# A change to a kernel

A Trainium2 kernel in raw Bass. Each change is traced through the code before it is run; then its result is given, and at the end why.

## The inputs

From the reference program:

~~~python
D_MODEL = 1024
BATCH = 1
SEQ = 1024
DEPTH = 1
ATTN_HEADS = 8
KV_HEADS = 2
Q_PER_KV = ATTN_HEADS // KV_HEADS
HEAD_DIM = 64
D_ATTN = ATTN_HEADS * HEAD_DIM
D_KV = KV_HEADS * HEAD_DIM
WINDOW = 128
BLOCK = 128
NUM_BUCKETS = 32
MAX_DISTANCE = 128
D_SSM = 512
SSM_GROUP = 16
N_SSM_GROUPS = D_SSM // SSM_GROUP
SSM_STATE = 64
N_DIRS = 2
N_BRANCHES = 2
EPS = 1e-6
NEG_INF = -1e30
D_IN = D_ATTN + 2 * D_KV + D_ATTN + 2 * D_SSM + N_BRANCHES * D_MODEL
SPLITS = (D_ATTN,
          D_ATTN + D_KV,
          D_ATTN + 2 * D_KV,
          2 * D_ATTN + 2 * D_KV,
          2 * D_ATTN + 2 * D_KV + D_SSM,
          2 * D_ATTN + 2 * D_KV + 2 * D_SSM)
GRID_W = 64
CTX_LEN = 256
D_RWKV = 512
D_CONV = 512
RWKV_HEAD = 64
RWKV_HEADS = D_RWKV // RWKV_HEAD
CONV_WIDTH = 3
LORA_W = 64
LORA_A = 64
LORA_G = 128
N_EXPERTS = 16
EC_CAPACITY = 2
D_EXPERT = 1024
NORM_EPS = 1e-6
GN_EPS = 64e-5
RWKV_COLS = 3 * D_RWKV + LORA_W + LORA_A + LORA_G
CONV_COLS = 3 * D_CONV
def setup_inputs(seed=0):
    out = dict(first_inputs(seed))
    for name, value in second_inputs(seed + 1).items():
        if name != "x":
            out[name + "_2"] = value
    return out
def setup_inputs(seed=0):
    import zlib
    import numpy as np
    out = dict(_drawn_inputs(seed))
    spreads = {}
    factors = {'norm_gain': 8.0,
     'b_gate': 8.0,
     'attn_sink': 8.0,
     'rel_bias_table': 2.845,
     'ssm_a_re': 64.0,
     'ssm_a_im': 40.56,
     'ssm_log_dt': 40.432,
     'ssm_b_re': 54.728,
     'ssm_b_im': 53.576,
     'ssm_c_re': 53.4,
     'ssm_c_im': 53.264,
     'b_glu': 8.0,
     'ctx_2': 16.882,
     'c_ctx_2': 23.427,
     'norm1_g_2': 5.202,
     'norm2_g_2': 35.408,
     'w_lora_up_2': 64.0,
     'a0_2': 2.703,
     'k_k_2': 43.808,
     'k_a_2': 4.899,
     'gn_g_2': 180.909,
     'gn_b_2': 200.0,
     'final_g_2': 7.427,
     'w0_2': 3.311}
    for name, (base, spread) in spreads.items():
        noise = np.random.default_rng([zlib.crc32(name.encode()), seed]).standard_normal(out[name].shape)
        drawn = base * np.exp(spread * noise) if base else spread * noise
        out[name] = __import__('jax').numpy.asarray(drawn.astype(out[name].dtype))
    for name, factor in factors.items():
        out[name] = (out[name] * factor).astype(out[name].dtype)
    return out
~~~

## The kernel

This version passes the check below. Parts that the changes do not touch are left out, as marked.

~~~python
import concourse.bass as bass
from concourse import mybir
from concourse.alu_op_type import AluOpType as ALU
from contextlib import ExitStack
from itertools import product
f32 = mybir.dt.float32
u32 = mybir.dt.uint32
f32r = mybir.dt.float32r
ACT = mybir.ActivationFunctionType
AX = mybir.AxisListType
ds = bass.ds
P = 128
S = 1024
D = 1024
# ... lines 15 to 27 left out
    def __init__(self, eng, sem, i=0, per=0):
        self.eng, self.sem, self.i, self.per, self.n = eng, sem, i, per, 0
# ... lines 30 to 39 left out
def hold(eng, passed):
    eng.sem_inc(passed, 1)
# ... lines 42 to 60 left out
    def sem(self, name):
        self.sems.append(self.nc.alloc_semaphore(f"{self.name}_{name}"))
        return self.sems[-1]
# ... lines 64 to 82 left out
def project_main(nc, T, I, parts, pj, rot, kept):
# ... lines 84 to 87 left out
    with Phase(nc, "pr") as ph:
# ... lines 89 to 102 left out
        vst = pj[:, 12:14, :]
        bin_ = late[:, 0:2 * NQ * GC].rearrange("p (r q c) -> p r q c", r=2, c=GC)
        tmp = late[:, 2048:2048 + 1152]
# ... lines 106 to 112 left out
        summed, evacuated = [q["summed0"], q["summed1"]], [q["evacuated0"], q["evacuated1"]]
# ... lines 114 to 122 left out
        with nc.Block() as block:
# ... lines 124 to 222 left out
            def _(dve):
# ... lines 224 to 311 left out
                def outputs(a):
                    dg = slice(a * DG, (a + 1) * DG)
                    w = [[up[:, r, a * DG:a * DG + GP, :], up[:, r, a * DG + GP:(a + 1) * DG, ::-1]] for r in range(2)]
                    tv = tmp.rearrange("p (d t c) -> p d t c", t=CT + 1, c=GC)
                    c = [spread(cin[:, r, dg], 2, CT + 1) for r in range(2)]
                    if a:
                        dve.wait_ge(q["kern"], a)
                        dve.wait_ge(q["ca_stored"], 16 * a)
                    for i, d in enumerate(sides):
                        me.mark(V.tensor_tensor(ca[:, 0, d], c[0][:, d], spread(w[0][i], 3, GC), ALU.mult))
                        me.mark(V.tensor_tensor(tv[:, d], c[1][:, d], spread(w[1][i], 3, GC), ALU.mult))
                    me.wait()
                    me.step(V.tensor_tensor(ca[:, 0], ca[:, 0], tv, ALU.subtract))
                    for i, d in enumerate(sides):
                        me.mark(V.tensor_tensor(ca[:, 1, d], c[0][:, d], spread(w[1][i], 3, GC), ALU.mult))
                        me.mark(V.tensor_tensor(tv[:, d], c[1][:, d], spread(w[0][i], 3, GC), ALU.mult))
                    me.wait()
                    V.scalar_tensor_tensor(ca[:, 1], ca[:, 1], -1.0, tv, ALU.mult, ALU.subtract).then_inc(q["ca_ready"], 1)
                    dve.wait_ge(q["ca_ready"], a + 1)
# ... lines 331 to 553 left out
def s5(nc, T, uc, I, yT, pj, rot, kept, branch):
    DG = 2 * GP
    W = 2 * DG * NCH
    with Phase(nc, "s5") as ph:
# ... lines 558 to 591 left out
        with nc.Block() as block:
            @block.sync
            def _(sp):
# ... lines 595 to 598 left out
                def outputs(a):
                    if a:
                        sp.wait_ge(q["y_done"], a)
                    sp.dma_start(ca[:], kept.ca[a]).then_inc(q["c_loaded"], 16)
                    for s in range(CT):
                        sp.dma_start(wi[s * GC:(s + 1) * GC, :, :, :], kept.taps[a, :, :, CT - 1 - s:2 * CT - 1 - s, :]).then_inc(q["c_loaded"], 16)
# ... lines 605 to 646 left out
            def _(act):
# ... lines 648 to 660 left out
                def outputs(a):
                    act.wait_ge(q["y_done"], a + 1)
                    if a:
                        act.wait_ge(q["y_back"], a)
                    to = yg[:].rearrange("p t (g b) c -> p b g t c", b=2)
                    for b in range(2):
                        nc.scalar.activation(to[:, b], pB[:, b, :].rearrange("p (g t c) -> p g t c", t=CT, c=GC), ACT.Gelu_apprx_tanh).then_inc(q["gelu_done"], 1)
# ... lines 668 to 693 left out
            def _(pe):
# ... lines 695 to 723 left out
                def outputs(a):
                    pe.wait_ge(q["c_loaded"], 16 * (1 + CT) * (a + 1))
                    pe.wait_ge(q["x_ready"], 2 * a + 2)
                    if a:
                        pe.wait_ge(q["y_turned"], 2 * a)
                    for gp in range(GP):
                        out = [pB[:, e, gp * P:(gp + 1) * P] for e in range(2)]
                        for e in range(2):
                            nc.tensor.matmul(out[e], um[:, a % 2, 2 * gp + e, :], wi[:, e * GP + gp].rearrange("p t c -> p (t c)"), start=True, stop=False)
                        for r in range(2):
                            for d in range(2):
                                for e in range(2):
                                    half, dg = slice(e * ST, (e + 1) * ST), d * GP + gp
                                    last = nc.tensor.matmul(out[e], x[half, r, dg, 2 * d:2 * d + NCH], ca[half, r, dg, 1 - d:1 - d + CT, :].rearrange("p t c -> p (t c)"),
                                                            start=False, stop=(r == 1 and d == 1))
                    last.then_inc(q["y_done"], 1)
# ... lines 740 to 807 left out
        w_loaded, summed, sig, gated, done = (ph.sem(n) for n in ("w_loaded", "summed", "sig", "gated", "done"))
# ... lines 809 to 839 left out
def merge(nc, w_dram, bg, hT, pj, merged, branch):
    with Phase(nc, "merge") as ph:
# ... lines 842 to 853 left out
        summed, sig, weighed, done, passed = (ph.sem(n) for n in ("summed", "sig", "weighed", "done", "passed"))
        with nc.Block() as block:
            @block.sync
            def _(sp):
                for b in range(KD):
                    sp.dma_start(merged[:, b, :], branch[b]).then_inc(a_loaded, 16)
                with sp.Fori(0, KD) as b:
# ... lines 861 to 864 left out
                    sp.dma_start(wb[:], w_dram[ds(b, 1), :, 2 * KD + 4:3 * KD].rearrange("o p k f -> (o p) k f")).then_inc(b_loaded, 16)
# ... lines 866 to 899 left out
            def _(act):
                for k in range(KD):
                    nc.scalar.activation(hh[:, k, :], hT[:, k, :], ACT.Copy).then_inc(h_hi, 1)
                with act.Fori(0, KD) as b:
                    for h in range(2):
                        act.wait_ge(summed, 2 * b + h + 1)
                        hold(act, passed)
                        for r in range(2):
                            nc.scalar.activation(sg[:, h, r, :], acc[:, 4 * h + r, :], ACT.Sigmoid,
                                                 bias=bg[:, ds(b + KD * r, 1)]).then_inc(sig, 1)
            @block.vector
            def _(dve):
# ... lines 912 to 916 left out
                with dve.Fori(0, KD) as b:
                    for h in range(2):
                        it = 2 * b + h
                        dve.wait_ge(sig, 2 * it + 2)
                        nc.vector.tensor_tensor(sg[:, h, 0:1, :], merged[:, ds(b, 1), h * 512:(h + 1) * 512], sg[:, h, 0:1, :], ALU.mult).then_inc(weighed, 1)
                        nc.vector.tensor_tensor(sg[:, h, 1, :], acc[:, 4 * h + 2, :], sg[:, h, 1, :], ALU.mult).then_inc(weighed, 1)
                        dve.wait_ge(weighed, 2 * it + 2)
                        nc.vector.tensor_tensor(merged[:, ds(b, 1), h * 512:(h + 1) * 512], sg[:, h, 0:1, :], sg[:, h, 1:2, :], ALU.add).then_inc(done, 1)
def out_norm(nc, name, parts, late, w_dram, split, x_dram, gate, gain, y_dram):
    wh, wl = split
    with Phase(nc, name) as ph:
# ... lines 928 to 930 left out
        sl = ph.sb("sl", [P, 2, KD, P], f32r)
        xt = ph.sb("xt", [P, 2, D])
# ... lines 933 to 943 left out
        with nc.Block() as block:
            @block.sync
            def _(sp):
                for dst, src in late:
                    sp.dma_start(dst, src).then_inc(q["late"], 16)
                for k in range(KD):
# ... lines 950 to 952 left out
                    if k < 2:
                        sp.dma_start(xt[:, k, :], x_dram[k * P:(k + 1) * P, :]).then_inc(x_loaded[k], 16)
                sp.dma_start(row[:], (gate if gate is not None else gain).to_broadcast([P, D])).then_inc(q["row_loaded"], 16)
                for b in range(2, NB):
                    sp.wait_ge(q["added"], b - 1)
                    sp.dma_start(xt[:, b % 2, :], x_dram[b * P:(b + 1) * P, :]).then_inc(x_loaded[b % 2], 16)
# ... lines 959 to 975 left out
            def _(act):
                def put(b):
# ... lines 978 to 980 left out
                    for t, n in parts:
                        nc.scalar.activation(sh[:, b % 2, k:k + n, :], t[:, :, b * P:(b + 1) * P], ACT.Copy).then_inc(q["s_hi"], 1)
# ... lines 983 to 986 left out
                for k in range(KD):
                    act.wait_ge(w_loaded[k % 4], 16 * (k // 4) + 16)
                    nc.scalar.activation(wh[:, k, :], w[:, k % 4, :], ACT.Copy).then_inc(q["w_hi"], 1)
# ... lines 990 to 1004 left out
            def _(dve):
# ... lines 1006 to 1020 left out
                for b in range(NB):
# ... lines 1022 to 1030 left out
                    if gate is not None:
                        nc.vector.tensor_tensor(yb, a, row[:], ALU.mult).then_inc(q["gated"], 1)
                        dve.wait_ge(q["gated"], b + 1)
                        nc.vector.tensor_tensor(yb, yb, xt[:, s, :], ALU.add).then_inc(q["added"], 1)
                        dve.wait_ge(q["added"], b + 1)
                        dve.sem_inc(q["ready"], 1)
                    else:
                        nc.vector.tensor_tensor(yb, a, xt[:, s, :], ALU.add).then_inc(q["added"], 1)
# ... lines 1039 to 1047 left out
def first_norm(nc, T, I, hT, gain, parts, ring, mod_dram):
    with Phase(nc, "n1") as ph:
        xt = ph.sb("xt", [P, 4, D])
# ... lines 1051 to 1066 left out
        with nc.Block() as block:
            @block.sync
            def _(sp):
                def load_x(b):
                    if b >= 4:
                        sp.wait_ge(q["normed"], b - 3)
                    sp.dma_start(xt[:, b % 4, :], I["x"][b * P:(b + 1) * P, :]).then_inc(x_loaded[b % 4], 16)
# ... lines 1074 to 1093 left out
            def _(act):
                def high(b):
                    k = slice(b * P, (b + 1) * P)
                    act.wait_ge(q["scaled"], 2 * b + 2)
                    nc.scalar.activation(parts[0][:, :, k], hT[:, :, k], ACT.Copy).then_inc(q["hi_done"], 1)
# ... lines 1099 to 1103 left out
                for b in range(NB):
# ... lines 1105 to 1107 left out
                    nc.scalar.activation(sq[:, b % 2, :], xt[:, b % 4, :], ACT.Square, accum_out=st[:, 0, b:b + 1]).then_inc(q["summed"], 1)
# ... lines 1109 to 1114 left out
            def _(dve):
# ... lines 1116 to 1129 left out
                for b in range(NB):
# ... lines 1131 to 1139 left out
                    V.tensor_scalar(xn[:, b % 2, :], xt[:, b % 4, :], st[:, 3, b:b + 1], None, ALU.mult).then_inc(q["normed"], 1)
# ... lines 1141 to 1203 left out
CTX = 256
TOK = CTX + S
# ... lines 1206 to 1208 left out
HP = 4
CK = 64
NCK = TOK // CK
CTX_CK = CTX // CK
# ... lines 1213 to 1232 left out
def mixer_norms(nc, T, blocks, parts):
    N = len(blocks)
    with Phase(nc, "n2") as ph:
        xt = ph.sb("xt", [P, 4, D])
# ... lines 1237 to 1244 left out
        with nc.Block() as block:
            @block.sync
            def _(sp):
                for b in range(N):
                    if b >= 4:
                        sp.wait_ge(q["normed"], b - 3)
                    sp.dma_start(xt[:, b % 4, :], blocks[b][0]).then_inc(x_loaded[b % 4], 16)
            @block.scalar
            def _(act):
# ... lines 1254 to 1260 left out
                def high(b):
                    act.wait_ge(q["scaled"], 4 * b + 4)
                    act.wait_ge(q["shifted"], 4 * b + 4)
                    nc.scalar.activation(parts[0][:, :, b * P:(b + 1) * P], val[:, b % 2], ACT.Copy).then_inc(q["hi_done"], 1)
                for b in range(N):
# ... lines 1266 to 1268 left out
                    nc.scalar.activation(sq[:], xt[:, b % 4, :], ACT.Square, accum_out=st[:, 0, b:b + 1]).then_inc(q["summed"], 1)
# ... lines 1270 to 1278 left out
            def _(dve):
# ... lines 1280 to 1291 left out
                for b in range(N):
# ... lines 1293 to 1301 left out
                    V.tensor_scalar(xn[:, b % 2, :], xt[:, b % 4, :], st[:, 3, b:b + 1], None, ALU.mult).then_inc(q["normed"], 1)
# ... lines 1303 to 1317 left out
def mixer_projections(nc, w_conv, w_rwkv, hT, taps, bx_dram, mu, cls, pT):
# ... lines 1319 to 1321 left out
    with Phase(nc, "sp") as ph:
# ... lines 1323 to 1334 left out
        with nc.Block() as block:
# ... lines 1336 to 1359 left out
            def _(pe):
                def product(i, banks, cols):
                    for bank, (a, e) in zip(banks, cols):
                        for k in range(KD):
                            last = split_product(nc, acc[:, bank, 0:e - a], (wh[:, i % 2], wl[:, i % 2]), hT, k, slice(a, e), k == 0, k == KD - 1)
                    last.then_inc(q["summed"], 1)
# ... lines 1366 to 1383 left out
            def _(act):
                flat = lambda m: m.rearrange("p c n -> p (c n)")
                for b in range(NC):
# ... lines 1387 to 1389 left out
                    nc.scalar.activation(bc[:, 1, :], flat(acc[:, 2:4, :]), ACT.Copy).then_inc(q["copied_c"], 1)
# ... lines 1391 to 1393 left out
                    nc.scalar.activation(bc[:, 0, :], flat(acc[:, 0:2, :]), ACT.Copy).then_inc(q["copied_b"], 1)
                for j in range(RW_N):
# ... lines 1396 to 1399 left out
                    nc.scalar.activation(raw[:, s, 0:CTX], acc[:, 3 * s, 0:CTX], ACT.Copy).then_inc(q["copied"], 1)
                    nc.scalar.activation(raw[:, s, CTX:TOK], flat(acc[:, 3 * s + 1:3 * s + 3, :]), ACT.Copy).then_inc(q["copied"], 1)
# ... lines 1402 to 1446 left out
def rwkv_prepare(nc, T, I, pT, nkk, asum, ac_dram, bonus_dram):
# ... lines 1448 to 1451 left out
    with Phase(nc, "rp") as ph:
# ... lines 1453 to 1475 left out
        with nc.Block() as block:
# ... lines 1477 to 1583 left out
            def _(dve):
# ... lines 1585 to 1620 left out
                def products(n):
                    c, b = piece(n)
                    x = own_x[c]
                    w, at = x.stop - x.start, slice(CTX + x.start, CTX + x.stop)
                    dve.wait_ge(q["affine"], n + 1)
                    if n >= 2:
                        dve.wait_ge(q["bonus_sum"], n - 1)
                    t = asum[:, b, x]
                    V.scalar_tensor_tensor(t, t, r_k[:, b:b + 1], pT[:, KB + b, at], ALU.mult, ALU.mult).then_inc(q["capped"], 1)
                    dve.wait_ge(q["capped"], n + 2)
                    V.tensor_tensor(kr[:, n % 2, 0:w], t, pT[:, RB + b, at], ALU.mult).then_inc(q["bonus_in"], 1)
# ... lines 1632 to 1653 left out
                for u in range(UNITS):
# ... lines 1655 to 1659 left out
                    if 10 <= u < 14:
                        products(u - 10)
                    if 18 <= u < 22:
                        products(u - 14)
                    if 15 <= u < 19:
                        weigh(u - 15)
                    if 20 <= u < 24:
                        weigh(u - 16)
                products(8)
                products(9)
                for n in range(8, PIECES):
                    weigh(n)
                    if n + 2 < PIECES:
                        products(n + 2)
def rwkv_chunks(nc, T, I, pT, nkk, ac_dram, y):
    LEVELS = 5
    with Phase(nc, "rc") as ph:
        q, t = [], []
# ... lines 1678 to 1684 stand in the diff
        ps = [ph.ps(f"ps{n}", [P, 2, 512]) for n in range(4)]
        for d in range(2):
            s = {n: ph.sem(f"{n}{d}") for n in names}
            s["loaded"] = [ph.sem(f"loaded{d}{i}") for i in range(2)]
            q.append(s)
            b = {}
            for n in ("ar", "lm", "lk"):
# ... lines 1692 to 1698 stand in the diff
            b["one"], b["last"] = (e[:, :, 0:1], e[:, :, CK:]) if d == 0 else (e[:, :, CK:], e[:, :, 0:1])
            b["e_end"] = ph.sb(f"e_end{d}", [P, 2, HP, 1])
            b["ac"] = ph.sb(f"ac{d}", [P, 2, 2, HP, CK])
            t.append(b)
        OWN = 7
        def crossed(n, d, w=CK):
            return ps[n][:, :, d * 2 * w:(d + 1) * 2 * w].rearrange("p f (j t) -> p j f t", t=w)
        def stayed(n, d, half=0):
            return ps[n][:, d, half * HP * CK:(half + 1) * HP * CK].rearrange("p (h t) -> p h t", t=CK)
        def paired(m):
            return m.rearrange("p (j f) t -> p j f t", f=2)
        def over(m):
            return spread(spread(m, 1, HP // 2), 2, 2)
# ... lines 1712 to 1715 left out
        def y_at(c, d):
            return (c * CK - CTX) if d == 0 else (TOK - CK - c * CK)
        def chunks(eng, body):
            for i in range(CTX_CK + 1):
                body(i, i % 2, (i + 1) // 2, None if i == 0 else "state" if i <= CTX_CK else "all", at(i, i < CTX_CK), at(i + 1, i + 1 < CTX_CK))
            with eng.Fori(CTX_CK // 2, NCK // 2 - 1) as m:
                body(2 * m + 1, 1, m + 1, "all", at(2 * m + 1, False), at(2 * m + 2, False))
                body(2 * m + 2, 0, m + 1, "all", at(2 * m + 2, False), at(2 * m + 3, False))
            body(NCK - 1, (NCK - 1) % 2, None, "all", at(NCK - 1, False), None)
        with nc.Block() as block:
            @block.sync
            def _(sp):
                sp.dma_start(ka[:, 0], I["kcols"][:, 1, :]).then_inc(ka_loaded, 16)
                def load(d, s, chunk):
                    sp.dma_start(t[d]["ac"][:, s], ac_dram[d, :, :, :, ds(chunk * CK, CK)]).then_inc(q[d]["loaded"][s], 16)
                for c in range(CTX_CK):
                    for d in range(2):
                        if c >= 2:
                            sp.wait_ge(q[d]["stk"], c - 1)
                        load(d, c % 2, c if d == 0 else CTX_CK - 1 - c)
                with sp.Fori(CTX_CK // 2, NCK // 2) as m:
                    for s in range(2):
                        for d in range(2):
                            sp.wait_ge(q[d]["stk"], 2 * m + s - 1)
                            hold(sp, passed)
                            load(d, s, (2 * m + s) if d == 0 else (NCK - 1 + CTX_CK - s - 2 * m))
            @block.gpsimd
            def _(pool):
# ... lines 1744 to 1752 left out
                for d in range(2):
                    pool.sem_inc(q[d]["state"], 1)
                    pool.sem_inc(q[d]["y_added"], 1)
                def factors(c, sl, half, place):
                    early = isinstance(c, int) and c < 2
                    for d in range(2):
# ... lines 1759 to 1768 left out
                        me.mark(G.tensor_tensor(b["tmp"][:], a, spread(ka[:, 0], 2, CK), ALU.mult))
# ... lines 1770 to 1773 left out
                        me.step(G.tensor_tensor(b["tmp"][:], b["tmp"][:], spread(ka[:, 1], 2, CK), ALU.add))
                        hold(pool, passed)
                        me.step(G.tensor_tensor(b["kst"][:, sl], b["tmp"][:], kb, ALU.mult))
                        hold(pool, passed)
                        me.mark(G.tensor_tensor(b["kst"][:, sl], b["kst"][:, sl], b["e_neg"][:], ALU.mult))
                        if not early:
                            pool.wait_ge(joint["g_done"], c - 1)
                        hold(pool, passed)
                        me.mark(G.tensor_tensor(b["ar"][:, sl, :, 0:CK], nk, b["e_out"], ALU.mult))
                        me.end()
                    for d in range(2):
                        b, s = t[d], q[d]
                        if not isinstance(c, int) or c >= CTX_CK + 2:
                            pool.wait_ge(joint["y_done"], c - 1 - CTX_CK)
                        pool.wait_ge(s["own"], OWN * c + OWN)
                        hold(pool, passed)
                        G.tensor_tensor(b["ar"][:, sl, :, CK:], pT[:, RB:RB + HP, ds(place(d), CK)], b["e_in"], ALU.mult).then_inc(s["stk"], 1)
                def body(i, sl, half, old, here, following):
                    for d in range(2):
                        b, s = t[d], q[d]
                        if old is not None:
                            pool.wait_ge(s["v_done"], i)
                        hold(pool, passed)
                        G.tensor_copy(b["vst"][:], pT[:, VB:VB + HP, ds(here(d), CK)]).then_inc(s["v_staged"], 1)
                    if following is not None:
# ... lines 1799 to 1802 left out
            def _(act):
                A = nc.scalar
                def decays(c, sl, half):
                    for d in range(2):
                        b, s = t[d], q[d]
                        act.wait_ge(s["loaded"][sl], 16 * half + 16)
                        if not (isinstance(c, int) and c == 0):
                            act.wait_ge(s["stk"], c)
                            act.wait_ge(s["kept"], c)
                        hold(act, passed)
                        A.activation(b["e_neg"][:], b["ac"][:, sl, 1], ACT.Exp, scale=DECAY).then_inc(s["decays"], 1)
                        A.activation(b["e_in"], b["ac"][:, sl, 1], ACT.Exp, scale=-DECAY).then_inc(s["decays"], 1)
                def keep(c, sl):
                    for d in range(2):
                        b, s = t[d], q[d]
                        act.wait_ge(s["decays"], 2 * c + 2)
                        if not (isinstance(c, int) and c < 2):
                            act.wait_ge(s["state"], c)
                        hold(act, passed)
                        A.activation(b["e_end"][:, sl], b["last"], ACT.Copy).then_inc(s["kept"], 1)
                def copy(done, count, dst, src, ready, scale=1.0):
                    for d in range(2):
                        act.wait_ge(joint[done] if done in joint else q[d][done], count)
                        hold(act, passed)
                        A.activation(dst(t[d]), src(d), ACT.Copy, scale=scale).then_inc(q[d][ready], 1)
                def transposed(i, l, sl):
                    copy("xt_done", LEVELS * i + l + 1, lambda b: b["xt"][:, sl], lambda d: stayed(1, d), "xt_next")
                def filled(c, sl):
                    for d in range(2):
                        if not (isinstance(c, int) and c < 2):
# ... lines 1833 to 1861 stand in the diff
                    transposed(i, 4, sl)
                    copy("v_done", i + 1, lambda b: b["v"][:], lambda d: stayed(3, d), "v_rows")
                    if following is not None:
                        keep(i + 1, 1 - sl)
                act.wait_ge(cleared, 5)
                decays(0, 0, 0)
# ... lines 1868 to 1874 stand in the diff
                V = nc.vector
                def masked(i, l):
                    for d in range(2):
                        b, s = t[d], q[d]
                        dve.wait_ge(joint["t1_done"], LEVELS * i + l + 1)
                        V.tensor_tensor(paired(b["t1"][:]), crossed(0, d), over(T.level[d][l + 1][:]), ALU.mult).then_inc(s["t1_ready"], 1)
                def advanced(i, l, sl):
                    for d in range(2):
                        b, s = t[d], q[d]
                        dve.wait_ge(joint["xp_done"], (LEVELS - 1) * i + l + 1)
                        V.tensor_tensor(paired(b["x"][:, sl]), paired(b["x"][:, sl]), crossed(0, d), ALU.subtract).then_inc(s["x_next"], 1)
                def lower(c, sl):
                    for d in range(2):
                        b, s = t[d], q[d]
                        dve.wait_ge(joint["pm_done"], c + 1)
                        V.tensor_tensor(paired(b["lm"][:, sl]), crossed(2, d, 2 * CK), over(T.minus[d][:]), ALU.mult).then_inc(s["lm_ready"], 1)
                def first(c, sl):
                    for d in range(2):
                        b, s = t[d], q[d]
                        dve.wait_ge(joint["pl_done"], c + 1)
                        dve.wait_ge(s["filled"], c + 1)
# ... lines 1896 to 1912 stand in the diff
                        dve.wait_ge(joint["s_done"], count)
                        V.tensor_tensor(paired(b["sum"][:]), crossed(3, d), paired(b["S"][:]), ALU.add).then_inc(s["summed"], 1)
                def advance_state(sl, count):
                    for d in range(2):
                        b, s = t[d], q[d]
# ... lines 1918 to 1932 stand in the diff
                        outputs(i - 1)
                    masked(i, 3)
                    if old is not None:
                        summed(i)
                    advanced(i, 3, sl)
                    if following is not None:
                        lower(i + 1, 1 - sl)
                    masked(i, 4)
                    if old is not None:
                        advance_state(1 - sl, i)
                    if following is not None:
                        first(i + 1, 1 - sl)
                    for d in range(2):
                        b, s = t[d], q[d]
                        dve.wait_ge(joint["xi_done"], i + 1)
                        V.tensor_tensor(b["xt"][:, sl], b["xt"][:, sl], stayed(1, d), ALU.subtract).then_inc(s["inverse"], 1)
                dve.wait_ge(cleared, 5)
                lower(0, 0)
                first(0, 0)
                chunks(dve, body)
                outputs(NCK - 1)
# ... lines 1954 to 1961 stand in the diff
                                k, h, at = slice(f * CK, (f + 1) * CK), 2 * j + c, (2 * d + j) * w
                                last = M(ps[n][c * CK:(c + 1) * CK, f, at:at + w], l(t[d])[k, h], r(t[d])[k, h], start=(i == 0), stop=(i == len(terms) - 1))
                    return last
                def staying(n, half, l, r):
                    for h, d, c in product(range(HP), range(2), range(2)):
                        k = slice(c * CK, (c + 1) * CK)
                        last = M(stayed(n, d, half)[k, h], l(t[d])[k, h], r(t[d])[k, h], start=True, stop=True)
                    return last
                def turned(out, m):
                    for j in range(HP // 2):
                        pair = slice(2 * j, 2 * j + 2)
                        last = nc.tensor.transpose(out[:, pair].rearrange("p h t -> p (h t)"), m[:, pair].rearrange("p h t -> p (h t)"), T.ident[:])
                    return last
                def lower(c, sl):
                    for d in range(2):
                        pe.wait_ge(q[d]["stk"], c + 1)
                    crossing(2, 2 * CK, (lambda b: b["bst"][:, sl], lambda b: b["ar"][:, sl])).then_inc(joint["pm_done"], 1)
                def lower_rows(c, sl):
# ... lines 1980 to 1982 left out
                    crossing(0, CK, (lambda b: b["ar"][:, sl, :, 0:CK], lambda b: b["bst"][:, sl])).then_inc(joint["pl_done"], 1)
                def products(i, l, sl):
                    for d in range(2):
                        if l == 0:
                            pe.wait_ge(q[d]["lm_ready"], i + 1)
                            pe.wait_ge(q[d]["x_ready"], i + 1)
                        else:
                            pe.wait_ge(q[d]["x_next"], (LEVELS - 1) * i + l)
                    crossing(0, CK, (lambda b: b["lm"][:, sl, :, 0:CK], lambda b: b["x"][:, sl])).then_inc(joint["t1_done"], 1)
                def x_turned(i, l, sl):
                    for d in range(2):
                        if l == 0:
                            pe.wait_ge(q[d]["x_ready"], i + 1)
                            if i:
                                pe.wait_ge(q[d]["inverse"], i)
                        else:
                            pe.wait_ge(q[d]["x_next"], (LEVELS - 1) * i + l)
                            pe.wait_ge(q[d]["xt_next"], LEVELS * i + l)
                        turned(stayed(1, d), t[d]["x"][:, sl]).then_inc(q[d]["xt_done"], 1)
                def advanced(i, l, sl):
                    for d in range(2):
                        pe.wait_ge(q[d]["t1_ready"], LEVELS * i + l + 1)
                        pe.wait_ge(q[d]["xt_next"], LEVELS * i + l + 1)
                    if l < LEVELS - 1:
                        crossing(0, CK, (lambda b: b["xt"][:, sl], lambda b: b["t1"])).then_inc(joint["xp_done"], 1)
                    else:
                        staying(1, 0, lambda b: b["t1"], lambda b: b["xt"][:, sl]).then_inc(joint["xi_done"], 1)
                def right_side(count, sl):
                    for d in range(2):
                        pe.wait_ge(q[d]["lk_ready"], count)
                        pe.wait_ge(q[d]["v_rows"], count)
                    crossing(2, CK, (lambda b: b["lk"][:, sl, :, 0:CK], lambda b: b["v"])).then_inc(g_crossed, 1)
                def right_side_of_state(count, sl):
                    for d in range(2):
# ... lines 2017 to 2027 stand in the diff
                    crossing(2, CK, (lambda b: b["u"], lambda b: b["lm"][:, sl, :, CK:]), (lambda b: b["v"], lambda b: b["lk"][:, sl, :, CK:])).then_inc(y_crossed, 1)
                def outputs_of_state(n, sl):
                    pe.wait_ge(y_crossed, n)
                    staying(2, 1, lambda b: b["S"], lambda b: b["ar"][:, sl, :, CK:]).then_inc(joint["y_done"], 1)
                def state(i, sl):
                    for d in range(2):
                        pe.wait_ge(q[d]["u_ready"], i)
                        pe.wait_ge(q[d]["b_rows"], i + 1)
                        pe.wait_ge(q[d]["k_rows"], i + 1)
                    crossing(3, CK, (lambda b: b["brows"][:, sl], lambda b: b["u"]), (lambda b: b["krows"][:, sl], lambda b: b["v"])).then_inc(joint["s_done"], 1)
                def body(i, sl, old, following):
                    products(i, 0, sl)
# ... lines 2040 to 2055 stand in the diff
                        b, s = t[d], q[d]
# ... lines 2057 to 2066 stand in the diff
                    x_turned(i, 3, sl)
                    products(i, 3, sl)
                    if old is not None:
                        state(i, 1 - sl)
                    advanced(i, 3, sl)
                    if following:
                        if old == "all":
                            for d in range(2):
                                pe.wait_ge(q[d]["y_added"], 2 * (i - CTX_CK) + 1)
                        lower(i + 1, 1 - sl)
                    x_turned(i, 4, sl)
                    products(i, 4, sl)
                    for d in range(2):
                        s = q[d]
                        if old is not None:
# ... lines 2082 to 2086 left out
                    for d in range(2):
                        turned(stayed(3, d), t[d]["vst"]).then_inc(q[d]["v_done"], 1)
                    if following:
                        lower_rows(i + 1, 1 - sl)
                    advanced(i, 4, sl)
                lower(0, 0)
                lower_rows(0, 0)
                for i in range(NCK):
                    body(i, i % 2, None if i == 0 else "state" if i <= CTX_CK else "all", i + 1 < NCK)
                right_side(NCK, (NCK - 1) % 2)
                right_side_of_state(NCK, (NCK - 1) % 2)
                solved(NCK, (NCK - 1) % 2)
                outputs(NCK, (NCK - 1) % 2)
                outputs_of_state(NCK - CTX_CK, (NCK - 1) % 2)
def rwkv_output(nc, T, I, pT, y, bonus_dram, bonus, aT_dram):
    with Phase(nc, "ro") as ph:
# ... lines 2103 to 2106 left out
        names = ("loaded", "mean", "centred", "squares", "var", "varp", "root", "own", "gate", "done", "stored")
# ... lines 2108 to 2161 left out
        T.ones_bd, T.mean_bd = (b2.sb(n, [P, P]) for n in ("ones_bd", "mean_bd"))
        T.ident2 = b2.sb("ident2", [P, CK])
        T.minus, T.plus = ([b2.sb(f"{n}{d}", [P, 2 * CK]) for d in range(2)] for n in ("minus", "plus"))
        T.level = [[b2.sb(f"level{d}{l}", [P, CK]) for l in range(6)] for d in range(2)]
# ... lines 2166 to 2201 left out
def route(nc, T, I, x2, h_dram, mod_dram, chosen, weight, ahead):
    with Phase(nc, "rt") as ph:
        xt = ph.sb("xt", [P, 2, D])
# ... lines 2205 to 2234 left out
        with nc.Block() as block:
            @block.sync
            def _(sp):
# ... lines 2238 to 2242 left out
                with sp.Fori(0, NB // 2) as j:
                    for s in range(2):
                        b = 2 * j + s
                        sp.wait_ge(q["normed"], b + 1)
                        sp.dma_start(xt[:, s, :], x2[ds(b * P, P), :]).then_inc(x_loaded[s], 16)
# ... lines 2248 to 2250 left out
            def _(act):
                for s in range(2):
                    act.sem_inc(xn_stored[s], 16)
                with act.Fori(0, NB // 2) as j:
                    for s in range(2):
                        b = 2 * j + s
                        act.wait_ge(x_loaded[s], 16 * j + 16)
                        nc.scalar.activation(sq[:], xt[:, s, :], ACT.Square, accum_out=st[:, 0:1]).then_inc(q["summed"], 1)
# ... lines 2259 to 2261 left out
                        act.dma_start(h_dram[ds(b * P, P), :], xn[:, s, :]).then_inc(xn_stored[s], 16)
                        for h in range(2):
# ... lines 2264 to 2267 left out
                            nc.scalar.activation(hT[:, k, :], pt[:, k, :], ACT.Copy).then_inc(q["hT_ready"], 1)
# ... lines 2269 to 2306 left out
            def _(dve):
# ... lines 2308 to 2313 left out
                with dve.Fori(0, NB // 2) as j:
                    for s in range(2):
# ... lines 2316 to 2322 left out
                        V.scalar_tensor_tensor(xn[:, s, :], xt[:, s, :], st[:, 3:4], a_row[:], ALU.mult, ALU.mult).then_inc(q["scaled"], 1)
# ... lines 2324 to 2347 left out
                with dve.Fori(0, NE // 2) as j:
                    for s in range(2):
                        x = 2 * j + s
                        dve.wait_ge(q["picked"], x + 1)
                        V.tensor_tensor(sel[:, s], spread(slots[:], 1, NB), placeT[:, :, ds(x, 1)].to_broadcast([P, NB, CAP]), ALU.is_equal).then_inc(q["marked"], 1)
# ... lines 2353 to 2363 left out
def experts(nc, T, I, h_dram, x2, gate_row, chosen, weight, raw, w_loaded, load_part):
    with Phase(nc, "ex") as ph:
# ... lines 2366 to 2386 left out
        with nc.Block() as block:
# ... lines 2388 to 2412 left out
            def _(pe):
# ... lines 2414 to 2420 left out
                def product(acc, ah, al, n, s, j):
                    pe.wait_ge(q["w_lo"], n + 1)
                    for kk in range(KP):
                        k = KP * j + kk
                        for h in range(2):
                            c = slice(h * 512, (h + 1) * 512)
                            nc.tensor.matmul(acc[:, c], ah[:, k, :], wh[:, s, kk, c], start=(k == 0), stop=False)
                            nc.tensor.matmul(acc[:, c], ah[:, k, :], wl[:, s, kk, c], start=False, stop=False)
                            last = nc.tensor.matmul(acc[:, c], al[:, k, :], wh[:, s, kk, c], start=False, stop=(k == KD - 1))
                    last.then_inc(q["used"], 1)
# ... lines 2431 to 2471 left out
            def _(act):
                def split(n):
# ... lines 2474 to 2476 left out
                    nc.scalar.activation(wh[:, n % RING], raw[:, n % RING], ACT.Copy).then_inc(q["w_hi"], 1)
                def rows_high(m):
                    for h in range(2):
                        act.wait_ge(q["xT_done"], 2 * m + h + 1)
                        nc.scalar.activation(xh[:, m % 2, halves[h], :], X[:, halves[h], :], ACT.Copy).then_inc(q["x_hi"], 1)
                def hidden_high(x):
                    for h in range(2):
                        act.wait_ge(q["hT_done"], 2 * x + h + 1)
                        nc.scalar.activation(hh[:, halves[h], :], X[:, halves[h], :], ACT.Copy).then_inc(q["h_hi"], 1)
# ... lines 2486 to 2595 left out
    T = Constants()
    with Phase(nc, "all") as top:
        T.ident = top.sb("ident", [P, P])
# ... lines 2599 to 2636 left out
def layout(x):
# ... lines 2638 to 2641 left out
    pairs = np.array([[p, p + 4] for p in range(4)]).ravel()
# ... lines 2643 to 2705 left out
def kernel(**inputs):
# ... lines 2707 to 2711 left out
    A = {n: nc.dram_tensor(f"in_{n}", a.shape, f32, kind="ExternalInput").ap() for n, a in arrays.items()}
# ... lines 2713 to 2716 left out
~~~

## The check

Each version is built for the chip and then run in the instruction-level simulator with its race detector on. The run must end, and the outputs must be finite and agree with the reference within bounds. A version can fail by a data race, a semaphore race, a deadlock, NaN or inf, wrong values, a read of memory that it has not written, or a refusal by the build. The simulator fills memory that was never written with NaN and refuses most reads of bytes that still belong to an earlier tile. The race detector takes semaphore waits and drains, with what follows from them, as order. Queue order serves between TensorE's matmuls and transposes, except in the row-tile case below; on another engine it does not order a compute instruction's write after an earlier compute instruction's read, whatever the distance. It also counts as data races, when nothing orders them, two engines on one PSUM bank and 32-partition quadrant, reads included; two matmuls from different row tiles of one tiling mode into one bank and quadrant; and two Pool instructions in which different Q7 cores both read or both write the same 16 partitions, the cores being counted from each operand's start partition. A wait on an engine's compute instruction covers its earlier compute instructions. Most reads of SBUF or PSUM bytes last written under another tensor's name are refused, padding included.

## Change 1, to the kernel above

~~~diff
--- before.py
+++ after.py
@@ -1678,7 +1678,7 @@
         ka = ph.sb("ka", [P, 2, HP])
         names = ("decays", "kept", "stk", "v_staged", "rows_done", "v_done", "lm_ready", "filled", "x_ready",
                  "lk_ready", "b_rows", "k_rows", "v_rows", "t1_ready", "xt_done", "xt_next", "x_next", "inverse",
-                 "g_ready", "u_ready", "y_added", "summed", "state", "own")
+                 "g_crossed", "g_ready", "u_ready", "y_added", "summed", "state", "own")
         ka_loaded, ka_made, cleared, passed = ph.sem("ka_loaded"), ph.sem("ka_made"), ph.sem("cleared"), ph.sem("passed")
         joint = {n: ph.sem(n) for n in ("pm_done", "pl_done", "pk_done", "t1_done", "xp_done", "g_done", "u_done", "y_done", "s_done", "xi_done")}
         g_crossed, y_crossed = ph.sem("g_crossed"), ph.sem("y_crossed")
@@ -1692,7 +1692,7 @@
                 b[n] = ph.sb(f"{n}{d}", [P, 2, HP, 2 * CK])
             for n in ("bst", "kst", "x", "xt", "brows", "krows"):
                 b[n] = ph.sb(f"{n}{d}", [P, 2, HP, CK])
-            for n in ("e_neg", "tmp", "t1", "vst", "v", "g", "gs", "u", "sum", "S"):
+            for n in ("e_neg", "tmp", "t1", "vst", "v", "g", "u", "sum", "S"):
                 b[n] = ph.sb(f"{n}{d}", [P, HP, CK])
             e = ph.sb(f"e{d}", [P, HP, CK + 1])
             b["e_in"], b["e_out"] = (e[:, :, 1:], e[:, :, :CK]) if d == 0 else (e[:, :, :CK], e[:, :, 1:])
@@ -1833,29 +1833,20 @@
                             act.wait_ge(joint["xi_done"], c - 1)
                         hold(act, passed)
                         A.activation(t[d]["x"][:, sl], spread(T.ident2[:], 1, HP), ACT.Copy, scale=-1.0).then_inc(q[d]["filled"], 1)
-                def right_side(count):
-                    for d in range(2):
-                        b, s = t[d], q[d]
-                        act.wait_ge(joint["g_done"], count)
-                        hold(act, passed)
-                        A.activation(paired(b["g"][:]), crossed(2, d), ACT.Copy).then_inc(s["g_ready"], 1)
-                        A.activation(b["gs"][:], stayed(2, d, 1), ACT.Copy).then_inc(s["g_ready"], 1)
                 def body(i, sl, half, old, here, following):
                     if following is not None:
                         decays(i + 1, 1 - sl, half)
                     transposed(i, 0, sl)
-                    if old is not None:
-                        right_side(i)
                     transposed(i, 1, sl)
                     if old is not None:
                         copy("u_done", i, lambda b: paired(b["u"][:]), lambda d: crossed(2, d), "u_ready", -1.0)
+                    transposed(i, 2, sl)
                     for d in range(2):
                         b, s = t[d], q[d]
                         act.wait_ge(s["rows_done"], i + 1)
                         hold(act, passed)
                         A.activation(b["brows"][:, sl], stayed(3, d), ACT.Copy, scale=-1.0).then_inc(s["b_rows"], 1)
                         A.activation(b["krows"][:, sl], stayed(3, d, 1), ACT.Copy).then_inc(s["k_rows"], 1)
-                    transposed(i, 2, sl)
                     if following is not None:
                         filled(i + 1, 1 - sl)
                     transposed(i, 3, sl)
@@ -1868,7 +1859,6 @@
                 filled(0, 0)
                 keep(0, 0)
                 chunks(act, body)
-                right_side(NCK)
                 copy("u_done", NCK, lambda b: paired(b["u"][:]), lambda d: crossed(2, d), "u_ready", -1.0)
             @block.vector
             def _(dve):
@@ -1896,17 +1886,26 @@
                         hold(dve, passed)
                         V.copy_predicated(paired(b["x"][:, sl]), over(T.level[d][0][:].bitcast(u32)), crossed(0, d)).then_inc(s["x_ready"], 1)
                 def outputs(c):
+                    dve.wait_ge(joint["y_done"], c - CTX_CK + 1)
+                    for n in range(2):
+                        for d in range(2):
+                            yv = y[:, :, ds(y_at(c, d), CK)]
+                            for o in range(2) if n == 0 else (d,):
+                                dve.wait_ge(q[o]["y_added"], 2 * (c - CTX_CK) + 1 + n)
+                            hold(dve, passed)
+                            if n == 0:
+                                V.tensor_tensor(paired(yv), crossed(2, d), paired(yv), ALU.add).then_inc(q[d]["y_added"], 1)
+                            else:
+                                V.tensor_tensor(yv, stayed(2, d, 1), yv, ALU.add).then_inc(q[d]["y_added"], 1)
+                def right_side(count):
                     for d in range(2):
                         b, s = t[d], q[d]
-                        yv = y[:, :, ds(y_at(c, d), CK)]
-                        dve.wait_ge(joint["y_done"], c - CTX_CK + 1)
-                        for o in range(2):
-                            dve.wait_ge(q[o]["y_added"], 2 * (c - CTX_CK) + 1)
-                        hold(dve, passed)
-                        V.tensor_tensor(paired(yv), crossed(2, d), paired(yv), ALU.add).then_inc(s["y_added"], 1)
-                        dve.wait_ge(s["y_added"], 2 * (c - CTX_CK) + 2)
-                        hold(dve, passed)
-                        V.tensor_tensor(yv, stayed(2, d, 1), yv, ALU.add).then_inc(s["y_added"], 1)
+                        dve.wait_ge(joint["g_done"], count)
+                        V.tensor_copy(paired(b["g"][:]), crossed(2, d)).then_inc(s["g_crossed"], 1)
+                    for d in range(2):
+                        b, s = t[d], q[d]
+                        dve.wait_ge(s["g_crossed"], count)
+                        V.tensor_tensor(b["g"][:], stayed(2, d, 1), b["g"][:], ALU.add).then_inc(s["g_ready"], 1)
                 def summed(count):
                     for d in range(2):
                         b, s = t[d], q[d]
@@ -1918,15 +1917,19 @@
                         dve.wait_ge(s["summed"], count)
                         dve.wait_ge(s["kept"], count)
                         V.tensor_tensor(b["S"][:], b["sum"][:], b["e_end"][:, sl].to_broadcast([P, HP, CK]), ALU.mult).then_inc(s["state"], 1)
+                def factor(c, sl, d):
+                    b, s = t[d], q[d]
+                    dve.wait_ge(joint["pk_done"], c + 1)
+                    V.tensor_tensor(paired(b["lk"][:, sl]), crossed(3, d, 2 * CK), over(T.plus[d][:]), ALU.mult).then_inc(s["lk_ready"], 1)
                 def body(i, sl, half, old, here, following):
                     masked(i, 0)
                     advanced(i, 0, sl)
-                    for d in range(2):
-                        b, s = t[d], q[d]
-                        dve.wait_ge(joint["pk_done"], i + 1)
-                        V.tensor_tensor(paired(b["lk"][:, sl]), crossed(3, d, 2 * CK), over(T.plus[d][:]), ALU.mult).then_inc(s["lk_ready"], 1)
+                    if old is not None:
+                        right_side(i)
                     masked(i, 1)
+                    factor(i, sl, 0)
                     advanced(i, 1, sl)
+                    factor(i, sl, 1)
                     masked(i, 2)
                     advanced(i, 2, sl)
                     if old == "all":
@@ -1954,8 +1957,8 @@
             @block.tensor
             def _(pe):
                 M = nc.tensor.matmul
-                def crossing(n, w, *terms):
-                    for j, s in product(range(HP // 2), range(2)):
+                def crossing(n, w, *terms, pairs=range(HP // 2)):
+                    for j, s in product(pairs, range(2)):
                         for i, (l, r) in enumerate(terms):
                             for d, c in product(range(2), range(2)):
                                 f = c ^ s ^ d
@@ -2017,11 +2020,13 @@
                         pe.wait_ge(q[d]["state"], count)
                     pe.wait_ge(g_crossed, count)
                     staying(2, 1, lambda b: b["ar"][:, sl, :, 0:CK], lambda b: b["S"]).then_inc(joint["g_done"], 1)
+                def keys(sl, j):
+                    return crossing(3, 2 * CK, (lambda b: b["kst"][:, sl], lambda b: b["ar"][:, sl]), pairs=(j,))
                 def solved(count, sl):
                     for d in range(2):
-                        pe.wait_ge(q[d]["g_ready"], 2 * count)
+                        pe.wait_ge(q[d]["g_ready"], count)
                         pe.wait_ge(q[d]["inverse"], count)
-                    crossing(2, CK, (lambda b: b["xt"][:, sl], lambda b: b["g"]), (lambda b: b["xt"][:, sl], lambda b: b["gs"])).then_inc(joint["u_done"], 1)
+                    crossing(2, CK, (lambda b: b["xt"][:, sl], lambda b: b["g"])).then_inc(joint["u_done"], 1)
                 def outputs(count, sl):
                     for d in range(2):
                         pe.wait_ge(q[d]["u_ready"], count)
@@ -2040,16 +2045,22 @@
                     x_turned(i, 0, sl)
                     if old is not None:
                         right_side(i, 1 - sl)
+                    for d in range(2):
+                        pe.wait_ge(q[d]["stk"], i + 1)
+                    keys(sl, 0)
+                    advanced(i, 0, sl)
+                    if old is not None:
                         right_side_of_state(i, 1 - sl)
-                    advanced(i, 0, sl)
-                    for d in range(2):
-                        pe.wait_ge(q[d]["stk"], i + 1)
-                    crossing(3, 2 * CK, (lambda b: b["kst"][:, sl], lambda b: b["ar"][:, sl])).then_inc(joint["pk_done"], 1)
+                    keys(sl, 1).then_inc(joint["pk_done"], 1)
                     x_turned(i, 1, sl)
                     products(i, 1, sl)
                     if old is not None:
                         solved(i, 1 - sl)
                     advanced(i, 1, sl)
+                    if old == "all":
+                        outputs(i, 1 - sl)
+                    x_turned(i, 2, sl)
+                    products(i, 2, sl)
                     for d in range(2):
                         pe.wait_ge(q[d]["lk_ready"], i + 1)
                     for d in range(2):
@@ -2057,10 +2068,6 @@
                         for half_, n in enumerate(("bst", "kst")):
                             last = turned(stayed(3, d, half_), b[n][:, sl])
                         last.then_inc(s["rows_done"], 1)
-                    x_turned(i, 2, sl)
-                    products(i, 2, sl)
-                    if old == "all":
-                        outputs(i, 1 - sl)
                     advanced(i, 2, sl)
                     if old == "all":
                         outputs_of_state(i - CTX_CK, 1 - sl)
~~~

### Trace

1. Inventory of the diff, in order.
 - Names: adds the per-direction semaphore "g_crossed", beside the existing phase-wide `g_crossed`.
 - Tiles: drops `gs` (one [P, HP, CK] tile per direction).
 - ACT: removes `right_side` and its call in `body`; moves `transposed(i, 2, sl)` before the brows/krows copies; removes the tail call `right_side(NCK)`.
 - DVE: `outputs` loops over n, then d; a new `right_side` reads ps[2] and writes `g`; a new `factor` replaces the lk loop; `body` is reordered.
 - PE: `crossing` takes `pairs`; `keys` writes ps[3] one j at a time; `solved` waits g_ready at `count` and has one term; `body` is reordered around keys, outputs and the row transposes.

2. Names and space. The semaphores come from `ph.sem(f"{n}{d}")`, so the new ones are g_crossed0 and g_crossed1, distinct from `ph.sem("g_crossed")`. SBUF shrinks. No printed use of `gs` remains. Nothing here stops the build.

3. Layout of ps[n], [P, 2, 512] f32: two banks per tile, eight in all. `crossed` at w=64 covers columns 0..255 of both banks; `stayed(.., half=1)` covers 256..511 of bank d. With w=128, `keys(sl, 0)` writes at = (2d+0)*128, that is 0..127 and 256..383; `keys(sl, 1)` writes 128..255 and 384..511. Together they equal the old full crossing. Each is a single term with start=True, so a later start clearing has_written loses nothing: no partial sum is open.

4. Can `keys(sl, 0)` overwrite ps[3] while ACT still copies v from it? For i ≥ 1, `right_side(i, 1 - sl)` stands before it and has `pe.wait_ge(q[d]["v_rows"], count)` for both d, with count = i, which is the copy made in body i-1. At i=0 no copy exists. DVE `factor` reads after `pk_done` i+1, and the row transposes that overwrite ps[3] wait `lk_ready` i+1 for both d. No collision here.

5. Row tiles in ps[2]. `crossing` feeds bank f from row half f; `staying` feeds bank d, partition half c, from row half c, so the two can meet from different row tiles. right_side to state has `pe.wait_ge(g_crossed, count)`; state to solved has g_ready, which follows g_done; outputs to outputs_of_state has y_crossed. Each pair has its wait.

6. DVE `right_side(count)`: `tensor_copy` takes one PSUM input; the add takes PSUM plus SBUF, and the Trainium skill's PSUM page allows one PSUM tensor input on VectorE. The add's read of `g` follows `dve.wait_ge(s["g_crossed"], count)`. Rewriting `g` at i=2 follows g_done 2, behind solved(1) in the PE queue, which waited on the add's g_ready. Sum of `g` and the stayed half: both use head index h = 2j+f, so one product of the sum equals the two old products.

7. DVE `outputs`, c=4: y_added starts at 1 by `pool.sem_inc`. n=0 waits both ≥ 1; n=1 waits its own ≥ 2; it ends at 3 each. c=5 waits 3. Shared y columns, d=0 at c=11 (448) and d=1 at c=12 (1216-768=448): n=0 at c=12 waits both ≥ 17, and after c=11 each is 1+2*8=17. Ordered.

8. Steady-state waits, body i=6. PE: products 0, right_side, keys 0, advanced 0 (needs DVE masked 0 and ACT transposed 0), g_done, pk_done, x_turned 1 and products 1 (need DVE advanced 0), solved (needs DVE right_side, placed right after advanced 0), advanced 1, outputs (needs ACT's u copy, after transposed 1), x_turned 2, products 2, rows (need factor 0 and 1, which DVE issues before masked 2), advanced 2 (needs transposed 2, now before ACT's rows copies). Pool's stk 7 was already demanded by `lower(6)` in body 5. No cycle inside a body.

9. Moved reads. Pool's `ar` rewrite for chunk c waits g_done c-1, after chunk c-2's keys in PE order. The waits guarding `kst` before its rewrite are among left-out lines, so that point stays unjudged. `lk[sl]` is rewritten only after pk_done i+1, behind the PE reads of the older chunk.

10. Last trip, counting g_ready. `chunks` runs i = 0..4, then `Fori(2, 9)` gives i = 5..18, then 19. DVE calls `right_side(i)` only `if old is not None`, so i = 1..19. Each call adds one per direction: g_ready ends at 19.

11. PE tail: `right_side(NCK, ...)`, `right_side_of_state(NCK, ...)`, then `solved(NCK, ...)` with `pe.wait_ge(q[d]["g_ready"], count)`, count = 20. Who supplies the twentieth? ACT's `right_side(NCK)` is deleted. DVE's tail is printed: `dve.wait_ge(cleared, 5)`, `lower(0, 0)`, `first(0, 0)`, `chunks(dve, body)`, `outputs(NCK - 1)`. Is a line added there? The hunk at old 1918 (15 lines) ends at old 1932, and the next begins at old 1954. Their new starts, 1917 with 19 lines and then 1957, leave 1933..1953 the same length. The printed lines from `outputs(i - 1)` to `outputs(NCK - 1)` are exactly those 21 lines. No `right_side(NCK)` exists on DVE.

12. Consequence: PE stays at g_ready ≥ 20 with 19. u_done 20 never comes, so ACT's `copy("u_done", NCK, ...)` blocks. y_done stops at 15, so DVE `outputs(19)`, waiting `c - CTX_CK + 1` = 16, blocks too. The block cannot end.

13. Weighing. The traced order and bank checks hold through body 19; the unseen kst wait is only a remote doubt. The missing last right-side call is certain on every schedule. The forecast is a hang in the tail of `rwkv_chunks`, with PE, ACT and DVE all waiting.

Verdict before the run: it deadlocks (chance of passing: 2 in 100).

### Result

The version deadlocked.

~~~text
DeadlockException: Deadlock detected!
simulate(): machine quiescent with 5 timeline(s) still parked — deadlock:
  The program has branches, so an instruction said to be still to come may never run.
  Core 0: PE is stuck at I-19429 (EventSemaphore, just before kernel.py:1966): rc_g_ready0 (Sem135) is 19 and must be >= 20. Everything found on this core that adds to it has run; DVE I-10593 (TensorTensor, kernel.py:1908) is the last in program order.
  Core 0: DVE is stuck at I-10659 (EventSemaphore, just before kernel.py:1897): rc_y_done (Sem111) is 15 and must be >= 16. PE I-19497 (Matmult, kernel.py:1971) would add 1, but comes 66 instructions after I-19429, where PE is stuck.
  Core 0: ACT is stuck at I-9919 (EventSemaphore, just before kernel.py:1827): rc_u_done (Sem110) is 19 and must be >= 20. PE I-19446 (Matmult, kernel.py:1966) would add 1, but comes 17 instructions after I-19429, where PE is stuck.
  Core 0: SP is stuck at I-19510 (EventSemaphore): barrier_Pool_Activation_PE_DVE_SP_release (Sem97) is 0 and must be >= 1. PL I-19513 (EventSemaphore, just before kernel.py:54) would add 4, but comes 1 instruction after I-19512, where PL is stuck; 12 more instructions would add to it.
  Core 0: PL is stuck at I-19512 (EventSemaphore, just before kernel.py:54): barrier_Pool_Activation_PE_DVE_SP_gather (Sem96) is 1 and must be >= 4. ACT I-19503 (Drain, just after kernel.py:1827) would add 1, but comes 5 instructions after I-9919, where ACT is stuck; 50 more instructions would add to it.
~~~

## Trying a fix

Step 11 found this fault: `rc_g_ready0` is 19 where PE's tail needs 20, so DVE (`rc_y_done` 15 of 16) and ACT (`rc_u_done` 19 of 20) wait behind it. The repair is `right_side(NCK)` on DVE, between `chunks(dve, body)` and `outputs(NCK - 1)`.

~~~diff
--- before.py
+++ after.py
@@ -1954,4 +1954,5 @@
                 first(0, 0)
                 chunks(dve, body)
+                right_side(NCK)
                 outputs(NCK - 1)
             @block.tensor
~~~

The call needs `g_done` 20, which PE's tail gives from `v_rows`, `lk_ready` and `state`, each at 20 after body 19. It lifts `g_crossed` and `g_ready` to 20, so `solved`, the `u` copy and `outputs` follow and `y_done` reaches 16. It must precede `outputs(NCK - 1)`. `g` was last read by `solved(19)`, before `g_done` 20. The remaining risk is a race in the tail that the deadlock hid; it looks small. Chance of passing: 90 in 100.

The patched version passed the check.

The run confirms that `right_side(NCK)` alone lets the block end, with no race or wrong value found in the simulator; the patched version was not run on a chip. The patch cures the fault: it supplies the last trip's sum of `g` and adds no other order. It gives up no part of the change, and the printed code shows no second place to mend. The guard on `kst` is still not printed, but the check passed with it.

## Why change 1 failed

A wait for at least a count passes only if the increments that can run without that wait add up to at least that count. The rule comes from the code's counts, and both runs agree.

Before the change, ACT's tail `right_side(NCK)` supplied the last two increments per direction, 40 against `2 * count`.

A chip would hang too: the Trainium skill's page on debugging hangs lists an unsatisfiable set of semaphore waits as a usual cause.

The trace in hindsight. The forecast was right. Step 11 decided it, and the trips in step 10 and the y_done count in step 12 hold.

Step 9 left the guard on `kst` open because its lines are not printed. The first run ended in the deadlock, with no race reported before it. The patched version keeps `keys(sl, 0)` and `keys(sl, 1)` where the change put them and passed with the race detector on, so the doubt named no second fault.

To carry over. When a per-iteration stage that lags one step moves to another engine, check that its drain call after the loop moves too. Count the increments before, in and after the loop against the last wait in the consumer's tail.
